# A change to a kernel

A Trainium2 kernel in raw Bass. Each change is traced through the code before it is run; then its result is given, and at the end why.

## The inputs

From the reference program:

~~~python
D_MODEL = 1024
BATCH = 1
SEQ = 256
DEPTH = 2
N_META = 16
BLOCK = 128
N_PAD = BLOCK - N_META
FOX_HEADS = 8
FOX_HEAD_DIM = D_MODEL // 16
FOX_WIDTH = FOX_HEADS * FOX_HEAD_DIM
GLA_HEADS = 4
GLA_WIDTH = D_MODEL // 2
GLA_DV = GLA_WIDTH // GLA_HEADS
GLA_DK = GLA_DV // 2
GLA_KWIDTH = GLA_HEADS * GLA_DK
GLA_GATE_RANK = 16
GLA_GATE_TEMP = 16.0
D_FF = ((8 * D_MODEL // 3 + 127) // 128) * 128
RMS_EPS = 1e-6
SPLIT_SIZES = (FOX_WIDTH, FOX_WIDTH, FOX_WIDTH, FOX_HEADS, GLA_KWIDTH, GLA_KWIDTH, GLA_WIDTH, GLA_GATE_RANK, GLA_WIDTH, D_MODEL, D_MODEL)
N_IN = 3 * FOX_WIDTH + FOX_HEADS + 2 * GLA_KWIDTH + 2 * GLA_WIDTH + GLA_GATE_RANK + 2 * D_MODEL
N_A_LAYERS = DEPTH // 2
N_B_LAYERS = DEPTH - N_A_LAYERS
MEM_TOKENS = 256
D_FF_2 = 2816
HEAD_DIM = 64
MEM_HEADS = 4
MEM_WIDTH = MEM_HEADS * HEAD_DIM
MLSTM_HEADS = 4
MLSTM_HEAD_DIM = 192
MLSTM_WIDTH = MLSTM_HEADS * MLSTM_HEAD_DIM
MLSTM_CHUNK = 128
CONV_WIDTH = 4
HEADS_PER_GROUP = 4
NUM_BUCKETS = 32
def setup_inputs(seed=0):
    out = dict(first_inputs(seed))
    for name, value in second_inputs(seed + 1).items():
        if name != "x":
            out[name + "_2"] = value
    return out
def setup_inputs(seed=0):
    import zlib
    import numpy as np
    out = dict(_drawn_inputs(seed))
    spreads = {}
    factors = {'g_gla_out': 2.799,
     'g_pre_ffn2': 3.656,
     'g_post_ffn2': 5.236,
     'ffn1_norm_2': 8.0,
     'ffn2_norm_2': 8.0,
     'mix_norm_2': 7.617,
     'mem_norm_2': 8.0,
     'mem_q_norm_2': 8.0,
     'mem_k_norm_2': 8.0,
     'a_h_norm_2': 41.966,
     'b_q_norm_2': 42.457,
     'kv_norm_2': 33.094,
     'kv_k_norm_2': 37.492,
     'rel_bias_2': 50.829}
    for name, (base, spread) in spreads.items():
        noise = np.random.default_rng([zlib.crc32(name.encode()), seed]).standard_normal(out[name].shape)
        drawn = base * np.exp(spread * noise) if base else spread * noise
        out[name] = __import__('jax').numpy.asarray(drawn.astype(out[name].dtype))
    for name, factor in factors.items():
        out[name] = (out[name] * factor).astype(out[name].dtype)
    return out
~~~

## The kernel

This version passes the check below. Parts that the changes do not touch are left out, as marked.

~~~python
import math
from contextlib import ExitStack
import numpy as np
import concourse.bass as bass
from concourse import mybir
F32 = mybir.dt.float32
F32R = mybir.dt.float32r
ALU = mybir.AluOpType
ACT = mybir.ActivationFunctionType
AX_X = mybir.AxisListType.X
P = 128
D = 1024
# ... lines 13 to 23 left out
LEAD = 4
AWAKE = 8
HEAD = 4
# ... lines 27 to 43 left out
TOK_TILES2 = [(0, 128), (128, 128)]
# ... lines 45 to 107 left out
W_IN_AT = dict(zip(("fq", "fk", "fv", "ff", "gq", "gk", "gv", "ga", "gr", "ma", "mb"), SPLIT_AT))
# ... lines 109 to 118 stand in the diff
LAST_BANK = (6, 7, 2, 3)
A_HEAD = [("ag", 0), ("aq", 0), ("av", 0), ("av", 1)]
A_ORDER = ([("aqk", 0), ("mkv", 0), ("aqk", 6), ("mkv", 2), ("aqk", 1), ("aqk", 7), ("aq", 1), ("mkv", 1), ("aqk", 2), ("mkv", 3), ("aqk", 8), ("av", 2),
# ... lines 122 to 125 left out
A_NORMS = [key for key in A_HEAD + A_ORDER if key[0] == "aq" or key[0] == "mkv" and key[1] < 2]
# ... lines 127 to 134 left out
A_NORM_BANK = (2, 7, 2, 7)
# ... lines 136 to 139 left out
def weights(IN):
    out = []
    def cols(key, wd, a, w=P, p=P):
# ... lines 143 to 173 left out
    a_slab = dict(aqk=lambda i: (wa, i * P, P), av=lambda i: (wa, 2 * ML_W + i * P, P), ao=lambda i: (wa, 3 * ML_W + i * P, P),
                  aq=lambda i: (wa, 4 * ML_W + 2 * ML_HEADS + i * P, P), mkv=lambda i: (IN["w_mem_kv_2"][0], i * P, P))
# ... lines 176 to 183 left out
    for name, l, s in B_HEAD + B_ORDER:
        cols((name, l, s), IN["b_w_q_2"][0] if name == "bq" else IN["w_mem_kv_2"][1], s * P)
    for d in range(KD):
        cols(("bo", 0, d), IN["b_w_out_2"][0], d * P)
    ffn2(7, "ffn2", 1)
# ... lines 189 to 195 stand in the diff
    for _ in main:
# ... lines 197 to 200 left out
        for _ in g:
# ... lines 202 to 206 left out
        self.nc, self.at = nc, base
    def take(self, name, *shape, dt=F32, rows=P):
        t = self.nc.alloc_sbuf_tensor_at(name, [rows] + list(shape), dt, offset=self.at)
        self.at += (4 * math.prod(shape) + 31) // 32 * 32
        assert self.at <= self.nc.sbuf_usable_end, (name, self.at)
        return t[tuple([slice(None)] * (1 + len(shape)))]
# ... lines 213 to 217 left out
def program(nc, IN, out):
    ctx = ExitStack()
    sems = {}
    def S(name):
        if name not in sems:
            sems[name] = ctx.enter_context(nc.semaphore(name))
        return sems[name]
    E, A, V, G, Y = nc.tensor, nc.scalar, nc.vector, nc.gpsimd, nc.sync
    plan = weights(IN)
    UNITS = len(plan)
    AT = {key: u for u, (key, *_) in enumerate(plan)}
# ... lines 229 to 232 left out
    fixed = Memory(nc, (nc.sbuf_base + 31) // 32 * 32)
# ... lines 234 to 241 left out
    gain1, gain2, gain3 = fixed.take("gain1", 108), fixed.take("gain2", 80), fixed.take("gain3", 54)
    eps = fixed.take("eps", 1)
    bf = fixed.take("bf", 2, rows=FOX_HEADS)
    gbias = fixed.take("gbias", 2, rows=4)
# ... lines 246 to 251 stand in the diff
    xs = start.take("xs", 3, D)
# ... lines 253 to 261 left out
    at = m1.take("at", GLA_HEADS, 2 * T1)
# ... lines 263 to 277 left out
    T = SEQ
# ... lines 279 to 292 left out
    a_km, a_qm = early.take("a_km", 4, T), early.take("a_qm", 2, T)
# ... lines 294 to 296 left out
    a_pp = [ma.take("a_pp0", T), ma.take("a_pp1", T), rst2[:, 0:T]]
    a_pt = [sqb[:, i, 0:T] for i in range(2)]
    assert ma.at <= f2.at
    ma.at = f2.at
    a_mp = ma.pair("a_mp", KD, T)
    xb = [ma.take(f"xb{i}", T + 4) for i in range(4)]
    vz, hz, hsq = ma.take("vz", 2, T), ma.take("hz", 2, T), ma.take("hsq", 2, T)
# ... lines 304 to 321 left out
    SSb = [mb.take(f"ssb{i}", 3 * T) for i in range(2)]
# ... lines 323 to 328 left out
    mb.at = f2.at
    bias = mb.take("bias", 12, T)
    ohb = mb.take("ohb", 1536)
    bsq = ohb.rearrange("p (a b) -> p a b", a=6)
# ... lines 333 to 336 left out
    b_pp, b_pt = [late.take(f"b_pp{i}", 2, T) for i in range(2)], [late.take(f"b_pt{i}", 2, T) for i in range(2)]
# ... lines 338 to 340 left out
    bank = [ctx.enter_context(nc.psum_tensor(f"bank{i}", [P, 512], F32)) for i in range(8)]
    def C(name):
        a, w = CONST_AT[name]
        return cst[:, a:a + w]
# ... lines 345 to 357 left out
        _, _, rows, a, w = plan[u]
        return t[0:rows, u % RING, 0:a * w].rearrange("p (a b) -> p a b", a=a)
    def flat(t, u):
        _, _, rows, a, w = plan[u]
# ... lines 362 to 395 left out
    MEM_UNITS = [(pair, i, t0, n, 2 * pair + hh, hh) for pair in range(2) for i, (t0, n) in enumerate(TOK_TILES2) for hh in range(2)]
    MEM_N = len(MEM_UNITS)
    B_UNITS_N = 2 * DIL_HEADS
# ... lines 399 to 406 stand in the diff
    B_BATCH_STEP = (0, 2, 3, 4, 6, 7)
# ... lines 408 to 411 left out
        pair, i, hh = n // 4, n // 2 % 2, n % 2
        return pair, i, hh, TOK_TILES2[i][0], TOK_TILES2[i][0] + P
    def mem_pair(m):
        return m // 2, m % 2, TOK_TILES2[m % 2][0]
    def b_raw(n):
        name, _, s = B_NORMS[n]
        return b_q[:, s, :] if name == "bq" else b_km[:, s, :]
    def sync_program():
# ... lines 420 to 424 left out
        for u, (key, pieces, rows, a, w) in enumerate(plan):
            if u in rest:
                c0, c1 = rest[u]
# ... lines 428 to 432 left out
        for n in range(4):
            i, c0 = n // 2, n % 2 * 512
# ... lines 435 to 439 left out
        def load(dst, src, sem="par"):
# ... lines 441 to 449 left out
        for c0 in (0, HD):
# ... lines 451 to 506 left out
    def tensor_program():
        c = Count()
        def mm(out_, lhsT, rhs, first, last):
            return E.matmul(out_, lhsT, rhs, start=first, stop=last, skip_group_check=True)
# ... lines 511 to 525 left out
        def stat(cols, b, after=None):
# ... lines 527 to 582 left out
        def project(key, x, M=P):
# ... lines 584 to 753 left out
        def mixer1(L):
# ... lines 755 to 849 left out
            def fox():
# ... lines 851 to 854 left out
                for i in range(FOX_N + 3):
# ... lines 856 to 872 left out
                    if 0 <= i - 3 < FOX_N:
                        pair, tl, t0, n, h, hh, W = units[i - 3]
# ... lines 875 to 886 left out
            for s in range(4):
                for name in MIX_OUT[L]:
                    u, o = AT[name, L, s], ofp if name == "fo" else ogp
                    for q in range(2):
# ... lines 891 to 895 left out
                        elif s == q == 0:
                            E.wait_ge(S("evac"), c.proj)
# ... lines 898 to 903 left out
            for d in range(HEAD, KD):
                u = AT["wo", L, d]
                E.wait_ge(S("m_free"), KD * L + 6 + d % 2 + 1)
                products(bank[d][:, 0:out_cols[1] - out_cols[0]], u, slab_cols(u, 0, P), xin(out_cols)).then_inc(S("used"), 1)
# ... lines 908 to 914 stand in the diff
                head_projects([(name, 0, i) for name, i in A_HEAD], x, FILL["a"])
                yield
                for name, i in A_ORDER:
                    if name == "mkv":
# ... lines 919 to 921 left out
                E.wait_ge(S("evac"), c.proj - 1)
# ... lines 923 to 946 left out
            def turns():
                for n, key in enumerate(A_VALUES):
# ... lines 949 to 951 left out
                    if c.tv > 0:
                        E.wait_ge(S("tv_c"), c.tv)
                    if c.turned > 0:
                        E.wait_ge(S("mem_c"), c.turned)
                    turn_values([vz[:, 0, :], vz[:, 1, :]], n % 2, TOK_TILES2, 6)
                    yield
            def norms():
                for n, key in enumerate(A_NORMS):
                    while c.step < A_STEP[key] + 2:
# ... lines 961 to 970 stand in the diff
                for h in range(ML_HEADS):
                    z = h % 2
                    sel = C("sel")[:, h * P:h * P + P]
                    while c.step < A_CELL_STEP[h]:
                        yield
# ... lines 976 to 982 stand in the diff
                    else:
                        E.wait_ge(S("a_w"), 2 * h)
                    if c.pairs > 0:
                        E.wait_ge(S("mem_o"), c.pairs)
# ... lines 987 to 1006 left out
                    def sums(o, lhs):
# ... lines 1008 to 1021 left out
            def memory():
                for i in range(MEM_N + 3):
                    while c.step < A_MEM_STEP + 3 * i // 2:
                        yield
# ... lines 1026 to 1032 stand in the diff
                    if 0 <= i - 2 < MEM_N:
                        g = i - 2
                        E.wait_ge(S("mem_p"), g + 1)
                        E.wait_ge(S("tv_c"), c.tv)
# ... lines 1037 to 1042 left out
                    if 0 <= i - 3 < MEM_N and i % 2 == 0:
                        E.wait_ge(S("mem_c"), i - 2)
                        E.wait_ge(S("a_w"), 2 * c.mub)
                        for g in (i - 4, i - 3):
                            pair, tl, t0, n, h, hh = MEM_UNITS[g]
# ... lines 1048 to 1061 left out
        def shared_kv():
# ... lines 1063 to 1072 left out
            def norms():
                while c.step < 2:
# ... lines 1075 to 1084 stand in the diff
                    while c.step < step:
                        yield
                    E.wait_ge(S("evac"), c.first + KV_ORDER.index(6 + i) + 1)
                    if c.tv > 0:
                        E.wait_ge(S("tv_c"), c.tv)
                    turn_values(kzb, i % 2, TOK_TILES2, 5)
                    yield
            weave(main(), [norms(), turns()], c)
        def mixer2b():
# ... lines 1094 to 1100 stand in the diff
                for i, key in enumerate(B_ORDER, HEAD):
                    if key[0] == "mkv":
                        E.wait_ge(S("mp_lo"), 2 * KD)
                    if i >= HEAD + 2:
                        E.wait_ge(S("evac"), c.proj - 1)
                    c.proj += 1
                    products(b_bank(i)[:, 0:T], AT[key], slab_cols(AT[key], 0, P), xm if key[0] == "mkv" else x).then_inc(S("used"), 1)
# ... lines 1108 to 1114 left out
                    yield
# ... lines 1116 to 1144 stand in the diff
                    for hh in range(2):
                        R = half_rows(hh)
                        m = mm(bank[hh][:, j * W:j * W + W], b_q[R, 2 * g + pair, t0:t0 + P], k_sh[R, 2 * g + pair, 0:W], True, True)
                        if g == groups[-1]:
                            m.then_inc(S("b_s"), 1)
            def dilated():
                for n in range(B_UNITS_N + 3):
                    while c.step < B_UNIT_STEP + n:
                        yield
                    if n in B_BATCH_STEP:
                        scores(B_BATCH_STEP.index(n))
                    if 0 <= n - 3 < B_UNITS_N and n % 2 == 0:
# ... lines 1157 to 1165 stand in the diff
                                for hh in range(2):
                                    v = (4 * g + 2 * pair + hh) * HD
                                    m = mm(b_outs(g)[half_rows(hh), t0:t0 + P], v_sh[:, k, v:v + HD],
# ... lines 1169 to 1180 left out
            def memory():
                for i in range(2 * MEM_PAIRS + 2):
                    while c.step < B_MEM_STEP + i:
                        yield
# ... lines 1185 to 1191 stand in the diff
                            E.wait_ge(S("mem_e"), MEM_N + 2 * m)
                        for hh in range(2):
                            R = half_rows(hh)
                            mm(bank[4 + hh][:, 0:T], b_q[R, 6 + pair, t0:t0 + P], b_km[R, pair, :], True, True).then_inc(S("mem_s"), 1)
                    if not odd and m > 0:
                        E.wait_ge(S("mem_d"), m)
                        if m == 1:
                            E.wait_ge(S("b_sb"), 2 * len(B_BATCHES))
# ... lines 1200 to 1205 left out
                    if odd and m > 0:
                        pair, tl, t0 = mem_pair(m - 1)
# ... lines 1208 to 1245 left out
    def scalar_program():
# ... lines 1247 to 1252 left out
        def own(ins):
            ins.then_inc(S("act"), 1)
            c.own += 1
        def wait_own():
            A.wait_ge(S("act"), c.own)
        def hi_until(n):
            while c.hi < min(n, UNITS):
                u = c.hi
                A.wait_ge(full[u % RING], full_at[u])
                if u >= RING:
                    A.wait_ge(S("used"), u - RING + 1)
                A.activation(flat(whi, u), flat(wraw, u), ACT.Copy).then_inc(S("hi"), 1)
                c.hi += 1
        def ahead(key):
            hi_until(AT[key] + 1 + LEAD)
        def squares(src, n, ready, part=range(KD)):
# ... lines 1269 to 1278 left out
        def rsqrt(dst, src, done):
            exp_ln()
            own(A.activation(dst, src, ACT.Ln, bias=eps[0:src.shape[0], :]))
            wait_own()
            A.activation(dst, dst, ACT.Exp, scale=-0.5).then_inc(S(done), 1)
        def stat(cols, b, dst=rst):
# ... lines 1285 to 1376 left out
        def turned(dst, tiles, tb, apart=False):
# ... lines 1378 to 1559 left out
        def mixer2a():
            tv0, hn0 = c.tv, c.hn
            taken = lambda key: c.first + A_TAKEN[key] + 1
            c.first = c.proj
            def tap(i):
                n = A_CONV.index(i)
                A.wait_ge(S("evac"), taken(("aqk", i)))
# ... lines 1567 to 1573 stand in the diff
                table[0] = "sigmoid"
# ... lines 1575 to 1618 left out
            def norms():
                for n, key in enumerate(A_NORMS):
# ... lines 1621 to 1627 stand in the diff
                while c.step < A_GATE_STEP:
# ... lines 1629 to 1633 left out
                A.activation(rowg[0:ML_HEADS, 3, :], rowg[0:ML_HEADS, 3, :], ACT.Exp, scale=-1.0).then_inc(S("a_em"), 1)
            def silus():
                for h in range(ML_HEADS):
# ... lines 1637 to 1641 left out
                    R = slice(r0, r0 + n)
# ... lines 1643 to 1678 left out
            def memory():
                for i in range(MEM_N + 3):
# ... lines 1681 to 1688 left out
                    if i < MEM_N:
                        z = i % 2
                        A.wait_ge(S("mem_nm"), i + 1)
# ... lines 1692 to 1698 stand in the diff
                        if tl == 1 and hh == 1:
# ... lines 1700 to 1708 left out
        def shared_kv():
            def square(s):
                A.wait_ge(S("evac"), c.first + KV_ORDER.index(s) + 1)
# ... lines 1712 to 1742 left out
            c.proj += 12
            c.hn_sq += 6
            hi_until(AT["g", 6, 0] + HEAD)
# ... lines 1746 to 1753 stand in the diff
                c.first = c.proj
                in_squares("b", cols2)
                hi_until(AT["bq", 0, 0] + HEAD + 1)
                stat(cols2, 7)
# ... lines 1758 to 1763 stand in the diff
                    yield
                for _ in range(B_IDLE):
                    yield
                for d in range(B_EARLY):
                    hi_until(AT["bo", 0, 0] + min(d + 1 + LEAD, RING))
                    yield
# ... lines 1770 to 1781 stand in the diff
                        yield
                    turned([b_vm[:, i, s * P:s * P + P] for i in range(2)], TOK_TILES2, 7)
            def dilated():
                for n in range(B_UNITS_N + 3):
                    while c.step < B_UNIT_STEP + n:
                        yield
                    for e in B_SCALES[n]:
# ... lines 1789 to 1792 left out
                        A.activation(dgb[z], C("flip"), ACT.Copy, scale=stat_a[:, 4 * z + 3:4 * z + 4]).then_inc(S("b_d"), 1)
# ... lines 1794 to 1803 left out
                    for e in exps:
                        z, W = e % 2, b_unit(e)[4]
# ... lines 1806 to 1819 left out
            def memory():
                for i in range(2 * MEM_PAIRS + 2):
# ... lines 1822 to 1824 left out
                    stats = (stat_b, cols_a)
# ... lines 1826 to 1837 left out
                    if not odd and m < MEM_PAIRS:
                        A.wait_ge(S("mem_nm"), MEM_N + m + 1)
                        if m == 0:
                            A.wait_ge(S("used"), AT["mkv", 1, 3] + 1)
                        elif m >= 2:
# ... lines 1843 to 1849 stand in the diff
                        if tl == 1:
# ... lines 1851 to 1864 left out
        c.hn_sq = 0
# ... lines 1866 to 1886 left out
    def vector_program():
        c = Count()
        def own(ins):
            ins.then_inc(S("dve"), 1)
            c.own += 1
        def wait_own():
            V.wait_ge(S("dve"), c.own)
        def lo_until(n):
            while c.lo < min(n, UNITS):
                u = c.lo
                V.wait_ge(S("hi"), u + 1)
                V.tensor_tensor(flat(wlo, u), flat(wraw, u), flat(whi, u).bitcast(F32), ALU.subtract).then_inc(lo_ready[u % RING], 1)
                c.lo += 1
        def ahead(key):
            lo_until(AT[key] + LEAD)
# ... lines 1902 to 1907 left out
        def rsqrt(dst, src, done, eps=EPS):
            u = ry[0:src.shape[0], 0:src.shape[1]]
            own(V.scalar_tensor_tensor(u, src, eps, dst, ALU.add, ALU.mult))
            wait_own()
            own(V.scalar_tensor_tensor(u, u, -0.5, dst, ALU.mult, ALU.mult))
            wait_own()
            V.scalar_tensor_tensor(dst, u, 1.5, dst, ALU.add, ALU.mult).then_inc(S(done), 1)
        def stat(cols, b, dst=rst):
# ... lines 1916 to 1958 left out
        def ffn(F, nxt):
# ... lines 1960 to 1981 left out
            for j in range(NF):
# ... lines 1983 to 1991 left out
                if F == 0 and j == 5:
# ... lines 1993 to 1995 left out
                    own(V.tensor_copy(gain1[:, 16:108], bank[6][0:P, 272:364]))
                    wait_own()
                    for a in (16, 80):
# ... lines 1999 to 2004 stand in the diff
# ... lines 2005 to 2072 left out
                        V.tensor_tensor(zb[i % 2][:, 0:w], b[:, 0:w], scaled, ALU.mult).then_inc(S("evac"), 1)
                    else:
                        V.tensor_copy(zb[i % 2][:, 0:w], b[:, 0:w]).then_inc(S("evac"), 1)
# ... lines 2076 to 2092 left out
                V.tensor_tensor(rst2[0:GATE_RANK, :], b[0:GATE_RANK, 0:T1], rst[0:GATE_RANK, :], ALU.mult).then_inc(S("evac"), 1)
                b = took(("gq", L, 0))
                V.scalar_tensor_tensor(gq[:, 0, :], b[:, 0:T1], GLA_DK ** -0.5, rst, ALU.mult, ALU.mult).then_inc(S("evac"), 1)
                b = took(("gq", L, 1))
                V.scalar_tensor_tensor(gq[:, 1, :], b[:, 0:T1], GLA_DK ** -0.5, rst, ALU.mult, ALU.mult).then_inc(S("evac"), 1)
                for q in range(2):
                    b = took(("gk", L, q))
                    V.tensor_tensor(gk[:, q, :], b[:, 0:T1], rst, ALU.mult).then_inc(S("evac"), 1)
# ... lines 2101 to 2111 left out
                    V.scalar_tensor_tensor(dst[64:128, 2 * s + 1, a0:a1], b[64:128, 0:a1 - a0], scale, rst[64:128, a0:a1], ALU.mult, ALU.mult).then_inc(S("evac"), 1)
# ... lines 2113 to 2139 left out
                    V.tensor_tensor(gr[:, i, q0:q1], b[:, 0:q1 - q0], rst[:, q0:q1], ALU.mult).then_inc(S("evac"), 1)
# ... lines 2141 to 2146 left out
                    V.tensor_tensor(smh[:, i, q0:q1], b[:, 0:q1 - q0], rst[:, q0:q1], ALU.mult).then_inc(S("evac"), 1)
# ... lines 2148 to 2313 left out
        def mixer2a():
            H4 = slice(0, ML_HEADS)
            rs = rst[:, N_META:T1]
            hn0 = c.hn
            ci, cf, mu, em = (rowg[H4, x, :] for x in range(4))
            def take(name, i):
                b = took((name, 0, i))
                if name == "aqk":
                    n = A_CONV.index(i)
                    if n >= 4:
                        V.wait_ge(S("a_conv"), n - 3)
                    ins = V.tensor_tensor(xb[n % 4][:, 3:3 + T], b[:, 0:T], rs, ALU.mult)
                elif name == "ao":
# ... lines 2327 to 2336 stand in the diff
                        if n >= 2:
                            V.wait_ge(S("tv_t"), c.tv - 1)
                        c.tv += 1
                    if name == "mkv":
                        ins = V.tensor_copy(dst, b[:, 0:T])
                    else:
                        ins = V.tensor_tensor(dst, b[:, 0:T], rst[:, N_META:T1], ALU.mult)
                ins.then_inc(S("evac"), 1)
# ... lines 2345 to 2357 left out
                V.tensor_tensor(cf, b[32:36, 0:T], rst[H4, N_META:T1], ALU.mult).then_inc(S("evac"), 1)
# ... lines 2359 to 2410 left out
            def convs():
                for n, i in enumerate(A_CONV):
# ... lines 2413 to 2417 left out
                    for j in range(1, 4):
                        ins = V.scalar_tensor_tensor(y, xb[n % 4][:, j:j + T], gain3[:, 6 + 12 * j + i:7 + 12 * j + i], y, ALU.mult, ALU.add)
# ... lines 2420 to 2426 left out
            def norms():
                for n, key in enumerate(A_NORMS):
                    while c.step < A_STEP[key] + 3:
# ... lines 2430 to 2446 stand in the diff
                for h in range(ML_HEADS):
# ... lines 2448 to 2476 left out
                    for q, (i, r0, n) in enumerate(A_PIECES[h]):
                        R = slice(r0, r0 + n)
                        ins = V.scalar_tensor_tensor(cell[i][R], bank[3][R, q * T:q * T + T], gain3[R, i:i + 1], tmp[R, 1, :], ALU.mult, ALU.mult)
                    ins.then_inc(S("a_cn"), 1)
            def memory():
                for i in range(MEM_N + 3):
                    while c.step < A_MEM_STEP + 3 * i // 2:
                        yield
                    if 0 <= i - 1 < MEM_N:
# ... lines 2486 to 2488 left out
                        own(V.reciprocal(rd, den))
                        wait_own()
                        V.tensor_scalar(a_pp[g % 3], a_pp[g % 3], rd, None, ALU.mult).then_inc(S("mem_p"), 1)
# ... lines 2492 to 2500 stand in the diff
                            to_lo(a_hm[1][:, pair, :], bank[7][:, 0:T], a_hm[0][:, pair, :], "mem_oh", pair + 1).then_inc(S("mem_o"), 1)
# ... lines 2502 to 2509 left out
        def add_out(d, key, nxt, banks):
            V.wait_ge(S("used"), AT[key] + 1)
            V.tensor_tensor(hT[:, d, N_META:T1], bank[banks[d]][:, 0:T], hT[:, d, N_META:T1], ALU.add).then_inc(S("h"), 1)
# ... lines 2513 to 2518 left out
                V.tensor_tensor(kraw[:, s, :], b[:, 0:T], rs, ALU.mult).then_inc(S("evac"), 1)
# ... lines 2520 to 2535 left out
                        V.tensor_tensor(kzb[s % 2], b[:, 0:T], rs, ALU.mult).then_inc(S("evac"), 1)
# ... lines 2537 to 2547 left out
                    V.scalar_tensor_tensor(k_sh[:, i, :], kraw[:, i, :], gain2[:, 77:78], ksq[:, i, :], ALU.mult, ALU.mult).then_inc(S("hn_out"), 1)
# ... lines 2549 to 2554 left out
        def mixer2b():
            hn0 = c.hn
            rs = rst[:, N_META:T1]
            def take(i):
                name, _, s = key = (B_HEAD + B_ORDER)[i]
                V.wait_ge(S("used"), AT[key] + 1)
                b = b_bank(i)[:, 0:T]
                c.proj += 1
                if name == "bq" and s < 6:
                    back = b_raw(i).rearrange("p (a t) -> p a t", a=2)[:, :, ::-1]
                    ins = V.tensor_tensor(back, b.rearrange("p (a t) -> p a t", a=2), rs.rearrange("p (a t) -> p a t", a=2), ALU.mult)
                elif name == "bq":
                    ins = V.tensor_tensor(b_raw(i), b, rs, ALU.mult)
                else:
                    ins = V.tensor_copy(b_raw(i) if i < len(B_NORMS) else b_vz[:, s % 2, :], b)
                ins.then_inc(S("evac"), 1)
            def main():
                begin(HEAD)
                add_squares(T, range(1, 8))
                lo_until(AT["bq", 0, 0] + HEAD + 1)
# ... lines 2575 to 2583 stand in the diff
                    yield
                for d in range(B_EARLY):
                    lo_until(AT["bo", 0, 0] + min(d + LEAD, RING))
                    yield
# ... lines 2588 to 2613 stand in the diff
                V.wait_ge(S("b_sb"), added)
                own(V.reduce_max(mx, SSb[hh][:, 0:3 * W], AX_X))
                wait_own()
                V.tensor_scalar(nm, mx, -1.0, None, ALU.mult).then_inc(S("b_nm"), 1)
# ... lines 2618 to 2643 left out
            def memory():
                for i in range(2 * MEM_PAIRS + 2):
# ... lines 2646 to 2648 left out
                    stats = (stat_b, cols_a)[m % 2]
                    if odd and m < MEM_PAIRS:
                        V.wait_ge(S("mem_e"), MEM_N + 2 * m + 2)
# ... lines 2652 to 2661 stand in the diff
                            to_lo(b_hm[1][:, pair, :], bank[7][:, 0:T], b_hm[0][:, pair, :], "mem_oh", 2 + pair + 1).then_inc(S("mem_o"), 1)
# ... lines 2663 to 2670 left out
        def turn_rows(k):
            V.wait_ge(S("turn"), k + 1)
            V.tensor_copy(hT[:, k, :], bank[4 + k % 4][:, 0:T1]).then_inc(S("turned"), 1)
# ... lines 2674 to 2719 left out
~~~

## The check

Each version is built for the chip and then run in the instruction-level simulator with its race detector on. The run must end, and the outputs must be finite and agree with the reference within bounds. A version can fail by a data race, a semaphore race, a deadlock, NaN or inf, wrong values, a read of memory that it has not written, or a refusal by the build. The simulator fills memory that was never written with NaN and refuses most reads of bytes that still belong to an earlier tile.

## Change 1, to the kernel above

~~~diff
--- before.py
+++ after.py
@@ -109,10 +109,10 @@
 B_HEAD = [("bq", 0, s) for s in (0, 2, 4, 1)]
 B_ORDER = [("bq", 0, 3), ("bq", 0, 5), ("mkv", 1, 0), ("bq", 0, 6), ("mkv", 1, 1), ("bq", 0, 7), ("mkv", 1, 2), ("mkv", 1, 3)]
 B_NORMS = (B_HEAD + B_ORDER)[0:10]
-B_NORM_AT, B_NORM_STEP = (2, 2, 2, 3, 4, 5, 6, 7, 8, 9), (2, 3, 3, 4, 4, 5, 6, 7, 8, 9)
-B_NORM_BANK, B_NORM_AFTER = (2, 3, 6, 7, 3, 6, 7, 7, 7, 7), (0, 0, 0, 0, 2, 3, 4, 7, 8, 9)
-B_UNIT_STEP, B_MEM_STEP, B_TURN_STEP = 4, 10, 11
-B_IDLE, B_EARLY = 5, 4
+B_GROUPS = [(0, (0, 1, 2)), (12, (3, 4, 5)), (None, (6,)), (24, (7,)), (None, (8,)), (28, (9,))]
+B_GROUP_AT, B_GROUP_STEP = (2, 4, 5, 6, 7, 8), (1, 4, 5, 6, 7, 8)
+B_UNIT_STEP, B_MEM_STEP, B_TURN_STEP = 3, 10, 10
+B_IDLE, B_EARLY = 4, 4
 B_ROW_AT = (4, 6, 8)
 B_BANK = (0, 2, 3, 6, 1, 4, 5, 7)
 RES_AT = (6, 8, 10, 12)
@@ -189,7 +189,7 @@
     return out
 class Count:
     def __init__(self):
-        self.own = self.hi = self.lo = self.proj = self.norm = self.ls = self.tv = self.hn = self.step = self.sums = self.turned = self.pairs = self.mub = 0
+        self.own = self.hi = self.lo = self.proj = self.norm = self.ls = self.tv = self.hn = self.step = self.sums = self.turned = self.pairs = self.mub = self.out = 0
         self.first, self.banks = 0, 2
 def weave(main, sides, count):
     count.step = 0
@@ -246,6 +246,7 @@
     tab = fixed.take("tab", 12, rows=BUCKETS + 1)
     stat_a, stat_b, cols_a = fixed.take("stat_a", 8), fixed.take("stat_b", 8), fixed.take("cols_a", 8)
     wau = fixed.take("wau", DEPTH, GLA_KW, rows=GATE_RANK)
+    rq = fixed.take("rq", 32)
     BASE = (fixed.at + 127) // 128 * 128
     start = Memory(nc, BASE)
     g1, g2, g3 = (start.take(n, P) for n in ("g1", "g2", "g3"))
@@ -399,8 +400,10 @@
     MEM_PAIRS = MEM_N // 2
     def b_bank(i):
         return bank[i if i < HEAD else HEAD + i % 2]
-    def b_norm_bank(n):
-        return bank[B_NORM_BANK[n]][:, 0:T]
+    def query_scale(at, pair, tile, hh):
+        c0 = at + 4 * pair + 2 * tile + hh
+        return rq[:, c0:c0 + 1]
+    HALVES = slice(63, 65)
     def half_rows(hh):
         return slice(64 * hh, 64 * hh + 64)
     B_BATCHES = [(0, 0, range(3)), (0, 1, range(2)), (0, 1, range(2, 3)), (1, 0, range(3)), (1, 1, range(2)), (1, 1, range(2, 3))]
@@ -908,7 +911,7 @@
         def mixer2a():
             x = xin(cols2)
             xm = lambda k, part: a_mp[part][:, k, :]
-            tv0, hn0 = c.tv, c.hn
+            tv0, hn0, out0 = c.tv, c.hn, c.out
             taken = lambda key: c.first + A_TAKEN[key] + 1
             def main():
                 c.banks = 6
@@ -961,10 +964,16 @@
                         yield
                     E.wait_ge(S("hn_sq"), hn0 + n + 1)
                     if n > 1:
-                        E.wait_ge(S("hn_out"), hn0 + n - 1)
+                        E.wait_ge(S("hn_rs"), hn0 + n - 1)
                     if c.mub > 0:
                         E.wait_ge(S("a_w"), 2 * c.mub)
-                    mm(bank[A_NORM_BANK[n]][:, 0:T], C("mean64"), hsq[:, n % 2, :], True, True).then_inc(S("hn_ms"), 1)
+                    if key[0] == "aq":
+                        for tile in range(2):
+                            m = mm(bank[A_NORM_BANK[n]][:, 2 * tile:2 * tile + 2], hsq[:, n % 2, tile * P:tile * P + P], C("mean64")[:, HALVES], True, True)
+                    else:
+                        m = mm(bank[A_NORM_BANK[n]][:, 0:T], C("mean64"), hsq[:, n % 2, :], True, True)
+                        c.out += 1
+                    m.then_inc(S("hn_ms"), 1)
                     c.hn += 1
                     yield
             def cells():
@@ -976,7 +985,7 @@
                     if h == 0:
                         E.wait_ge(S("a_mu"), 1)
                         E.wait_ge(S("evac"), c.first + 6)
-                        E.wait_ge(S("hn_out"), hn0 + 2)
+                        E.wait_ge(S("hn_rs"), hn0 + 2)
                         for i, (c0, n) in enumerate(TOK_TILES2):
                             m = E.transpose(bank[5][:, 4 * i:4 * i + 4], rowg[0:ML_HEADS, 0, c0:c0 + n], ident[0:4, 0:4])
                         m.then_inc(S("a_ct"), 1)
@@ -1026,7 +1035,7 @@
                     if i < MEM_N:
                         pair, tl, t0, n, h, hh = MEM_UNITS[i]
                         if i == 0:
-                            E.wait_ge(S("hn_out"), hn0 + 4)
+                            E.wait_ge(S("hn_out"), out0 + 2)
                         else:
                             E.wait_ge(S("mem_e"), i)
                         mm(bank[2][:, 0:T], a_qm[:, pair, t0:t0 + n], a_km[:, h, :], True, True).then_inc(S("mem_s"), 1)
@@ -1075,10 +1084,10 @@
                     yield
                 for i in range(6):
                     E.wait_ge(S("hn_sq"), c.hn + 1)
-                    if c.hn >= 2:
-                        E.wait_ge(S("hn_out"), c.hn - 1)
+                    E.wait_ge(S("hn_rs"), c.hn - 1)
                     mm(bank[6 + i % 2][:, 0:T], C("mean64"), ksq[:, i, :], True, True).then_inc(S("hn_ms"), 1)
                     c.hn += 1
+                    c.out += 1
                     yield
             def turns():
                 for i, step in enumerate(KV_TURN):
@@ -1094,7 +1103,7 @@
             x = xin(cols2)
             xm = lambda k, part: b_mp[part][:, k, :]
             xo = lambda k, part: hd[part][:, k, :] if k < 6 else b_hm[part][:, k - 6, :]
-            hn0, tv0 = c.hn, c.tv
+            hn0, tv0, out0 = c.hn, c.tv, c.out
             def main():
                 head_projects(B_HEAD, x, FILL["b"])
                 yield
@@ -1116,29 +1125,34 @@
                 yield
                 yield
             def norms():
-                for n in range(len(B_NORMS)):
-                    while c.step < B_NORM_AT[n]:
-                        yield
-                    E.wait_ge(S("hn_sq"), hn0 + n + 1)
-                    if n == 0:
-                        E.wait_ge(S("evac"), c.first + HEAD)
-                    if B_NORM_AFTER[n] > 0:
-                        E.wait_ge(S("hn_out"), hn0 + B_NORM_AFTER[n])
-                    mm(b_norm_bank(n), C("mean64"), bsq[:, n % 6, :], True, True).then_inc(S("hn_ms"), 1)
-                    c.hn += 1
+                for q, (at, members) in enumerate(B_GROUPS):
+                    while c.step < B_GROUP_AT[q]:
+                        yield
+                    E.wait_ge(S("hn_sq"), hn0 + members[-1] + 1)
+                    if q == 0:
+                        E.wait_ge(S("evac"), c.first + 1)
+                    else:
+                        E.wait_ge(S("hn_rs"), hn0 + q)
+                    if at is None:
+                        m = mm(bank[7][:, 0:T], C("mean64"), bsq[:, members[0] % 6, :], True, True)
+                    else:
+                        for j, n in enumerate(members):
+                            for tile in range(2):
+                                m = mm(bank[7][:, 4 * j + 2 * tile:4 * j + 2 * tile + 2], bsq[:, n % 6, tile * P:tile * P + P], C("mean64")[:, HALVES], True, True)
+                    m.then_inc(S("hn_ms"), 1)
             def turns():
                 for s in range(2):
                     while c.step < B_TURN_STEP + s:
                         yield
                     E.wait_ge(S("evac"), c.first + 10 + s + 1)
-                    E.wait_ge(S("hn_out"), hn0 + len(B_NORMS))
+                    E.wait_ge(S("hn_rs"), hn0 + len(B_GROUPS))
                     E.wait_ge(S("tv_c"), c.tv)
                     turn_values([b_vz[:, 0, :], b_vz[:, 1, :]], s, TOK_TILES2, 7)
             def scores(b):
                 pair, i, groups = B_BATCHES[b]
                 t0 = TOK_TILES2[i][0]
                 W = t0 + P
-                E.wait_ge(S("hn_out"), hn0 + (3, 6)[pair])
+                E.wait_ge(S("evac"), c.first + (3, 6)[pair])
                 if b > 0:
                     E.wait_ge(S("b_sb"), 2 * b)
                 for j, g in enumerate(groups):
@@ -1157,9 +1171,7 @@
                         pair, i, _, t0, W = b_unit(n - 3)
                         ns = i + 1
                         E.wait_ge(S("b_c"), n - 2)
-                        if n == 4:
-                            E.wait_ge(S("hn_out"), hn0 + 6)
-                        elif i == 0:
+                        if pair == 1 and i == 0:
                             E.wait_ge(S("b_out"), 3)
                         for g in range(3):
                             for k in range(ns):
@@ -1185,7 +1197,7 @@
                     m, odd = i // 2, i % 2
                     if not odd and m < MEM_PAIRS:
                         pair, tl, t0 = mem_pair(m)
-                        E.wait_ge(S("hn_out"), hn0 + 8 + 2 * pair)
+                        E.wait_ge(S("hn_out"), out0 + 1 + pair)
                         if m == 0:
                             E.wait_ge(S("evac"), c.first + 12)
                         else:
@@ -1567,7 +1579,8 @@
                 A.activation(a_qk[:, i, :], xb[n % 4][:, 0:T], ACT.Copy, scale=gain3[:, 6 + i:7 + i]).then_inc(S("a_tap"), 1)
             def squared(key):
                 A.wait_ge(S("evac"), taken(key))
-                A.activation(hsq[:, c.hn_sq % 2, :], hz[:, c.hn_sq % 2, :], ACT.Square).then_inc(S("hn_sq"), 1)
+                src = a_qm[:, key[1], :] if key[0] == "aq" else hz[:, key[1], :]
+                A.activation(hsq[:, c.hn_sq % 2, :], src, ACT.Square).then_inc(S("hn_sq"), 1)
                 c.hn_sq += 1
             def sigmoids(a):
                 A.wait_ge(S("evac"), taken(("ao", a + 2)))
@@ -1621,7 +1634,10 @@
                     while c.step < A_STEP[key] + 2:
                         yield
                     A.wait_ge(S("hn_ms"), hn0 + n + 1)
-                    rsqrt(hsq[:, n % 2, :], bank[A_NORM_BANK[n]][:, 0:T], "hn_rsq")
+                    if key[0] == "aq":
+                        rsqrt(rq[:, 24 + 4 * key[1]:28 + 4 * key[1]], bank[A_NORM_BANK[n]][:, 0:4], "hn_rsq")
+                    else:
+                        rsqrt(hsq[:, n % 2, :], bank[A_NORM_BANK[n]][:, 0:T], "hn_rsq")
                     c.hn += 1
                     yield
             def gates():
@@ -1692,7 +1708,8 @@
                         if i >= 3:
                             A.wait_ge(S("mem_t"), i - 2)
                         exp_ln()
-                        A.activation(a_pp[i % 3], bank[2][:, 0:T], ACT.Exp, bias=stat_b[:, 4 * z + 1:4 * z + 2],
+                        pair, tl, t0, n, h, hh = MEM_UNITS[i]
+                        A.activation(a_pp[i % 3], bank[2][:, 0:T], ACT.Exp, bias=stat_b[:, 4 * z + 1:4 * z + 2], scale=query_scale(24, pair, tl, hh),
                                      accum_out=stat_b[:, 4 * z + 2:4 * z + 3]).then_inc(S("mem_e"), 1)
                     if 0 <= i - 3 < MEM_N:
                         pair, tl, t0, n, h, hh = MEM_UNITS[i - 3]
@@ -1746,8 +1763,6 @@
         def mixer2b():
             hn0 = c.hn
             def square(n):
-                if n >= 6:
-                    A.wait_ge(S("hn_out"), hn0 + n - 5)
                 A.wait_ge(S("evac"), c.first + n + 1)
                 A.activation(bsq[:, n % 6, :], b_raw(n), ACT.Square).then_inc(S("hn_sq"), 1)
             def main():
@@ -1758,6 +1773,7 @@
                 A.wait_ge(S("bias_out"), 16 * 3)
                 for n in range(HEAD):
                     square(n)
+                hi_until(AT["bq", 0, 0] + HEAD + 3)
                 yield
                 for i, key in enumerate(B_ORDER, HEAD):
                     ahead(key)
@@ -1770,12 +1786,14 @@
                 yield
                 yield
             def norms():
-                for n in range(len(B_NORMS)):
-                    while c.step < B_NORM_AT[n]:
-                        yield
-                    A.wait_ge(S("hn_ms"), hn0 + n + 1)
-                    rsqrt(bsq[:, n % 6, :], b_norm_bank(n), "hn_rsq")
-                    c.hn += 1
+                for q, (at, members) in enumerate(B_GROUPS):
+                    while c.step < B_GROUP_STEP[q]:
+                        yield
+                    A.wait_ge(S("hn_ms"), hn0 + q + 1)
+                    if at is None:
+                        rsqrt(bsq[:, members[0] % 6, :], bank[7][:, 0:T], "hn_rsq")
+                    else:
+                        rsqrt(rq[:, at:at + 4 * len(members)], bank[7][:, 0:4 * len(members)], "hn_rsq")
             def turns():
                 for s in range(2):
                     while c.step < B_TURN_STEP + s:
@@ -1843,7 +1861,8 @@
                             A.wait_ge(S("mem_t"), MEM_N + m - 1)
                         exp_ln()
                         for hh in range(2):
-                            A.activation(b_pp[m % 2][:, hh, :], bank[4 + hh][:, 0:T], ACT.Exp, bias=stats[m % 2][:, 2 + hh:3 + hh],
+                            pair, tl, t0 = mem_pair(m)
+                            A.activation(b_pp[m % 2][:, hh, :], bank[4 + hh][:, 0:T], ACT.Exp, bias=stats[m % 2][:, 2 + hh:3 + hh], scale=query_scale(24, pair, tl, hh),
                                          accum_out=stats[m % 2][:, 4 + hh:5 + hh]).then_inc(S("mem_e"), 1)
                     if odd and m > 0:
                         pair, tl, t0 = mem_pair(m - 1)
@@ -1999,6 +2018,9 @@
                         own(V.tensor_scalar(gain1[:, a:a + 16], gain1[:, a:a + 16], 0.5, None, ALU.mult))
                     own(V.tensor_scalar(gain2[:, 72:74], gain2[:, 72:74], HD ** -0.5, None, ALU.mult))
                     own(V.tensor_scalar(gain2[:, 76:77], gain2[:, 76:77], HD ** -0.5, None, ALU.mult))
+                    wait_own()
+                    own(V.tensor_tensor(gain2[:, 74:76], gain2[:, 74:76], gain2[:, 72:74], ALU.mult))
+                    own(V.tensor_tensor(gain2[:, 77:78], gain2[:, 77:78], gain2[:, 76:77], ALU.mult))
                 if F == 4 and 6 <= j < 10:
                     q = j - 6
                     V.wait_ge(S("mem_turn"), q + 1)
@@ -2327,10 +2349,7 @@
                     ins = V.tensor_tensor(a_og[:, i, :], b[:, 0:T], rs, ALU.mult)
                 else:
                     if (name, i) in A_NORMS:
-                        n = A_NORMS.index((name, i))
-                        dst = hz[:, n % 2, :]
-                        if n >= 2:
-                            V.wait_ge(S("hn_out"), hn0 + n - 1)
+                        dst = a_qm[:, i, :] if name == "aq" else hz[:, i, :]
                     else:
                         n = A_VALUES.index((name, i))
                         dst = vz[:, n % 2, :]
@@ -2430,17 +2449,17 @@
                         yield
                     V.wait_ge(S("hn_rsq"), hn0 + n + 1)
                     V.wait_ge(S("evac"), c.first + A_TAKEN[key] + 1)
-                    rsqrt(hsq[:, n % 2, :], bank[A_NORM_BANK[n]][:, 0:T], "hn_rs")
-                    V.wait_ge(S("hn_rs"), hn0 + n + 1)
-                    g = 72 if key[0] == "aq" else 74
                     if key[0] == "aq":
-                        ins = V.scalar_tensor_tensor(a_qm[:, key[1], :], hz[:, n % 2, :], gain2[:, g:g + 1], hsq[:, n % 2, :], ALU.mult, ALU.mult)
+                        rsqrt(rq[:, 24 + 4 * key[1]:28 + 4 * key[1]], bank[A_NORM_BANK[n]][:, 0:4], "hn_rs")
+                        V.wait_ge(S("hn_rs"), hn0 + n + 1)
                     else:
+                        rsqrt(hsq[:, n % 2, :], bank[A_NORM_BANK[n]][:, 0:T], "hn_rs")
+                        V.wait_ge(S("hn_rs"), hn0 + n + 1)
                         for hh in range(2):
                             R = slice(64 * hh, 64 * hh + 64)
-                            ins = V.scalar_tensor_tensor(a_km[R, 2 * key[1] + hh, :], hz[R, n % 2, :], gain2[R, g:g + 1], hsq[R, n % 2, :],
+                            ins = V.scalar_tensor_tensor(a_km[R, 2 * key[1] + hh, :], hz[R, key[1], :], gain2[R, 74:75], hsq[R, n % 2, :],
                                                          ALU.mult, ALU.mult)
-                    ins.then_inc(S("hn_out"), 1)
+                        ins.then_inc(S("hn_out"), 1)
                     c.hn += 1
                     yield
             def cells():
@@ -2492,9 +2511,12 @@
                     if i < MEM_N:
                         mx, nm = (stat_b[:, 4 * (i % 2) + y:4 * (i % 2) + y + 1] for y in range(2))
                         V.wait_ge(S("mem_s"), i + 1)
+                        if i == 0:
+                            V.wait_ge(S("hn_rs"), hn0 + 4)
+                        pair, tl, t0, n, h, hh = MEM_UNITS[i]
                         own(V.reduce_max(mx, bank[2][:, 0:T], AX_X))
                         wait_own()
-                        V.tensor_scalar(nm, mx, -1.0, None, ALU.mult).then_inc(S("mem_nm"), 1)
+                        V.scalar_tensor_tensor(nm, mx, -1.0, query_scale(24, pair, tl, hh), ALU.mult, ALU.mult).then_inc(S("mem_nm"), 1)
                     if 0 <= i - 3 < MEM_N:
                         pair, tl, t0, n, h, hh = MEM_UNITS[i - 3]
                         if tl == 1 and hh == 1:
@@ -2575,9 +2597,10 @@
                 stat(cols2, 7)
                 for i in range(HEAD):
                     take(i)
+                lo_until(AT["bq", 0, 0] + HEAD + 3)
                 yield
                 for i, key in enumerate(B_ORDER, HEAD):
-                    ahead(key)
+                    lo_until(AT[key] + min(i - HEAD + 3, LEAD))
                     take(i)
                     yield
                 for _ in range(B_IDLE):
@@ -2588,26 +2611,32 @@
                 yield
                 yield
             def norms():
-                for n, (name, _, s) in enumerate(B_NORMS):
-                    while c.step < B_NORM_STEP[n]:
-                        yield
-                    V.wait_ge(S("hn_rsq"), hn0 + n + 1)
-                    V.wait_ge(S("evac"), c.first + n + 1)
-                    rsqrt(bsq[:, n % 6, :], b_norm_bank(n), "hn_rs")
-                    V.wait_ge(S("hn_rs"), hn0 + n + 1)
-                    g = 75 if name == "mkv" else 76 if s < 6 else 73
-                    V.scalar_tensor_tensor(b_raw(n), b_raw(n), gain2[:, g:g + 1], bsq[:, n % 6, :], ALU.mult, ALU.mult).then_inc(S("hn_out"), 1)
-                    c.hn += 1
+                for q, (at, members) in enumerate(B_GROUPS):
+                    while c.step < B_GROUP_STEP[q]:
+                        yield
+                    V.wait_ge(S("hn_rsq"), hn0 + q + 1)
+                    if at is None:
+                        n = members[0]
+                        rsqrt(bsq[:, n % 6, :], bank[7][:, 0:T], "hn_rs")
+                        V.wait_ge(S("hn_rs"), hn0 + q + 1)
+                        V.wait_ge(S("evac"), c.first + n + 1)
+                        V.scalar_tensor_tensor(b_raw(n), b_raw(n), gain2[:, 75:76], bsq[:, n % 6, :], ALU.mult, ALU.mult).then_inc(S("hn_out"), 1)
+                    else:
+                        rsqrt(rq[:, at:at + 4 * len(members)], bank[7][:, 0:4 * len(members)], "hn_rs")
+                        V.wait_ge(S("hn_rs"), hn0 + q + 1)
             def add_bias(b):
                 pair, i, groups = B_BATCHES[b]
-                W, g0, n = TOK_TILES2[i][0] + P, groups[0], len(groups)
+                W = TOK_TILES2[i][0] + P
                 if b == 0:
                     V.wait_ge(S("bias_in"), 16 * 12)
                 V.wait_ge(S("b_s"), 2 * b + 2)
+                V.wait_ge(S("hn_rs"), hn0 + pair + 1)
                 for hh in range(2):
                     h = 2 * pair + hh
-                    V.tensor_tensor(SSb[hh][:, g0 * W:(g0 + n) * W].rearrange("p (g w) -> p g w", g=n), bank[hh][:, 0:n * W].rearrange("p (g w) -> p g w", g=n),
-                                    bias[:, 4 * g0 + h:4 * (g0 + n - 1) + h + 1:4, T - W:T], ALU.add).then_inc(S("b_sb"), 1)
+                    for j, g in enumerate(groups):
+                        ins = V.scalar_tensor_tensor(SSb[hh][:, g * W:g * W + W], bank[hh][:, j * W:j * W + W], query_scale(12 * pair, g, i, hh),
+                                                     bias[:, 4 * g + h, T - W:T], ALU.mult, ALU.add)
+                    ins.then_inc(S("b_sb"), 1)
                     yield hh
             def greatest(hh, W, added):
                 mx, nm = (stat_a[:, 4 * hh + y:4 * hh + y + 1] for y in range(2))
@@ -2652,10 +2681,13 @@
                         V.reciprocal(stats[:, 6:8], stats[:, 4:6]).then_inc(S("mem_r"), 1)
                     if not odd and m < MEM_PAIRS:
                         V.wait_ge(S("mem_s"), MEM_N + 2 * m + 2)
+                        if m % 2 == 0:
+                            V.wait_ge(S("hn_rs"), hn0 + 4 + m)
                         for hh in range(2):
                             own(V.reduce_max(stats[:, hh:hh + 1], bank[4 + hh][:, 0:T], AX_X))
                         wait_own()
-                        V.tensor_scalar(stats[:, 2:4], stats[:, 0:2], -1.0, None, ALU.mult).then_inc(S("mem_nm"), 1)
+                        c0 = 24 + 2 * m
+                        V.scalar_tensor_tensor(stats[:, 2:4], stats[:, 0:2], -1.0, rq[:, c0:c0 + 2], ALU.mult, ALU.mult).then_inc(S("mem_nm"), 1)
                     if odd and m > 0:
                         pair, tl, t0 = mem_pair(m - 1)
                         if tl == 1:
~~~

### Trace

1. Hunks in order.
 - Constants: `B_NORM_*` becomes `B_GROUPS`, with members (0,1,2), (3,4,5), (6), (7), (8), (9). The unit step goes 4→3, the turn step 11→10 and idle 5→4.
 - `Count` gains `out`. `rq` is a fixed tile, 32 fp32 wide (128 bytes per partition). `query_scale` and `HALVES` are new.
 - Tensor, mixer2a: aq statistics become [128,2] products. Waits move from `hn_out` to `hn_rs`. The memory wait becomes `out0 + 2`.
 - Tensor, shared_kv: `hn_rs` with `c.hn - 1`, and `c.out` counts.
 - Tensor, mixer2b: grouped statistics in bank 7. Scores wait on `evac`, and the `n == 4` wait is removed.
 - Scalar: squares read `a_qm`. rsqrt goes into `rq`. Exp takes `scale=`. The wait in `square(n)` is removed, and `hi_until` is extended.
 - Vector: gains 72:74 and 76 are folded into 74:76 and 77. The `hn_out` wait in take is removed. Bias is added with the scale, and the negated maxima are scaled.

2. Statistic layout. The product has `lhsT = bsq[:, n % 6, tile*P:tile*P+P]` and rhs `mean64[:, 63:65]`. The output is 128 tokens by 2 columns. `mean64` also serves as the 128×128 per-head mean, so columns 63 and 64 belong to halves 0 and 1. Columns `4*j + 2*tile + half` match `at + 4*pair + 2*tile + hh`. Group 0 holds s=0,2,4, which scores read as `2*g + pair` with pair 0. Group 1 holds s=1,3,5 with at=12, and the read is `12*pair`. Items 7 and 9 are s=6,7 at 24 and 28, and the memory reads `6 + pair`. The dilated queries are stored reversed within each 128 tokens. Statistics and scores both take their columns from that same stored tile, so scale row and score row agree.

3. Algebra. A score row is multiplied by its query's scale. The query gain is per head dimension, so it can be moved onto the key: 74:76 times 72:74, and 77 times 76. `HD ** -0.5` is already in 72:74 and 76, so it enters once. A `wait_own()` stands between the half-gain writes and the products. The scale is positive, so `-max*scale` is the maximum of the scaled row. The dilated bias is added after scaling, and the maximum is taken from SSb. Each operand form is legal: [P,1] fp32 scalars, and one PSUM input per Vector instruction.

4. Counters in mixer2a. A_NORMS is aq0, mkv0, aq1, mkv1. `hn_ms`, `hn_rsq` and `hn_rs` rise by 4, `hn_out` by 2, and Tensor `c.out` by 2. shared_kv adds 6 to each, giving hn 10 and out 8. In mixer2b `hn_rs` runs 11 to 16 and `hn_out` 9 to 10. Memory pair 0 waits for `8+1` and pair 1 for `8+2`, the two mkv groups. The first shared_kv wait is `hn_rs >= 3`, already reachable. Whether mixer1 uses these semaphores is in lines left out.

5. Could `hsq` be overwritten too soon in mixer2a? Square 3 writes `hsq[:, 1]`, last read by Vector's mkv0 product. The old wait in take was Vector waiting for `hn_out >= hn0+2`, which Vector itself increments. For the passing version to run, norm 1 must therefore stand before take(mkv1) in Vector's order, and the A steps are unchanged. Scalar waits for that take's `evac`. The Trainium skill ("PSUM — Partial Sum Buffer") says Vector's queue is strict FIFO and that engine-attached updates fire on completion. It does not state in-order completion for Vector in so many words, but the kernel leans on it already: both `a_km` halves are published by one increment. Square 2 on `hsq[:, 0]` closes likewise: norm 0 on Vector comes after `hn_rsq`, hence after `hn_ms`, the end of Tensor's read.

6. Is `a_qm` ready for Tensor? The take writes it with `evac`, Scalar waits `evac` then posts `hn_sq`, and Tensor waits `hn_sq`. Bank 2 at the first memory score: norm 2 was its last user, and `hn_out` of mkv1 follows it on Vector. The write of `a_qm` now comes earlier, at the head. What `early` overlays is left out. Projections continued after the old write as well, so the projection input is not under it.

7. Could `bsq` be overwritten in mixer2b? Slots 0,1,2 are reused by squares 6,7,8. Scalar reaches group 0 at step 1 and waits `hn_ms`, before main's item 4. Square 9 reuses slot 3. Group 1 is handled at step 4, before item 7. Both orders close without the removed wait.

8. Does group 0 deadlock? Scalar and Vector block at step 1, while Tensor issues group 0 at step 2, after product 4. Product 4 needs hi and lo of unit base+4. `hi_until(base + HEAD + 3)` and `lo_until(base + HEAD + 3)` both stand before that yield and cover units to base+6. Group 0 needs `hn_sq` 13, from head squares already issued, and `evac` first+1. Vector at item 4 asks lo only to base+7. At item 5 it asks base+9, which Scalar's `ahead` at item 4 supplies. Group 1 at step 4 follows product 6, covered by base+6. Product 6 waits `evac` first+5, which is take(4), before Vector's step 2. This closes.

9. Bank 7 holds every statistic. Group 0 follows `evac` first+1, which comes after Vector's stat read. Group q waits `hn_rs` 10+q, so both readers are done. Turns wait for 16. Every product has start and stop, so cleared bits harm nothing.

10. Scores. Batch 0 waits `evac` first+3, so banks 0 and 1 are drained. Batch 3 waits first+6. `k_sh` was written earlier on Vector than those takes. `add_bias` waits `hn_rs` 11 or 12, set by Vector's own norms at steps 1 and 4, before unit work for those pairs. Slices `g*W` and `j*W` match the old layout. Dropping the `n == 4` wait leaves the output banks. Old statistics 6 to 9 used bank 7 without being in that wait, so the outputs lie elsewhere, and the new statistics never touch them. `b_outs` is left out.

11. Memory in mixer2b: m=0 waits `hn_rs` 14, groups 0 to 3, with item 7 among them; m=2 waits 16. Scalar reads `rq` after `mem_nm`, which follows those waits. `c0 = 24 + 2*m` equals `24 + 4*pair + 2*tl`.

12. No fault is found. The riskiest new access is Scalar's square into `hsq[:, 1]` without the `hn_out` wait. It is closed by `A.wait_ge(S("evac"), taken(key))` together with Vector's queue order. Remaining doubt lies in the left-out overlays under `a_qm` and in the shifted unit steps. The forecast is a pass.

Verdict before the run: it passes the check (chance of passing: 79 in 100).

### Result

The version passed the check. It also gave the right result on a Trainium2 chip.

## Why change 1 passed

A near version failed with a data race:

~~~text
RaceCondition: Single-core race (core 0)
WRITE(ry_57) without proper synchronization with prior op READ(ry_57) which is DVE instruction #1934, but this WRITE is only synchronized with DVE instructions through #1933.
Prior Instruction I-31125 : DVE TensorScalarPtr wait:S[dve]>=278 out=[dt.float32@rq_72_set+28:[[32, 128], [1, 4]]] in=[dt.float32@ry_57_set:[[272, 128], [1, 4]], 1.5, dt.float32@rq_72_set+28:[[32, 128], [1, 4]]] op0=AluOpType.add reverse0=False op1=AluOpType.mult reverse1=False apply_transpose=False is_tensor_scalar_addr=False is_scalar_tensor_tensor=True is_tensor_tensor_scan=False negate_second_output=False  update:S[hn_rs]++1
[cut]
~~~

From that version to this one:

~~~diff
--- before.py
+++ after.py
@@ -2452,4 +2452,5 @@
                     if key[0] == "aq":
                         rsqrt(rq[:, 24 + 4 * key[1]:28 + 4 * key[1]], bank[A_NORM_BANK[n]][:, 0:4], "hn_rs")
+                        V.wait_ge(S("hn_rs"), hn0 + n + 1)
                     else:
                         rsqrt(hsq[:, n % 2, :], bank[A_NORM_BANK[n]][:, 0:T], "hn_rs")
@@ -2623,4 +2624,5 @@
                     else:
                         rsqrt(rq[:, at:at + 4 * len(members)], bank[7][:, 0:4 * len(members)], "hn_rs")
+                        V.wait_ge(S("hn_rs"), hn0 + q + 1)
             def add_bias(b):
                 pair, i, groups = B_BATCHES[b]
~~~

The easiest place to break was the Vector scratch tile `ry`, shared by every Vector `rsqrt`. Its last instruction reads `u`, a slice of `ry`, and increments only `done`, not `dve`. The next `rsqrt` starts by writing `u`, with no wait of its own. The helper's two `wait_own()` calls do not cover that last read.

Before the change, `V.wait_ge(S("hn_rs"), ...)` followed each of these norm calls, because the normalised data were written next. A query norm now stops at its `rq` columns and has no such consumer. The wait could look needless, but it still orders the `ry` read before the next `ry` write.

The near version lacks exactly these waits in both query branches. The prior op in the message reads `ry_57`, writes `rq_72_set+28` and updates `S[hn_rs]`. Offset 28 is `24 + 4*key[1]` for `("aq", 1)`, and also the `at` of the group `(28, (9,))`. The first is the likelier: after the group, Vector's `memory` waits for `hn_rs` at `hn0 + 4 + m` with m = 2, which is that group's count, while `norms` in `mixer2a` has no such wait. The writer is not printed; it is likely the first op of the next `rsqrt`, for `("mkv", 1)`. The rule, that a Vector write after an earlier Vector instruction's read of the same bytes needs proper synchronization, comes from the message. The grouped branch regains its wait too, but there Tensor waits `hn_rs` at `hn0 + q` before each later group, so the next group's `rsqrt` is already ordered through `hn_ms` and `hn_rsq`; removing that wait alone was not run. Whether the overlap would give wrong data on a chip was not run.

The trace in hindsight. The forecast was right, but the trace did not close the decisive risk: no step mentions `ry`, the helper's shared scratch.

Step 12 named the square into `hsq[:, 1]` as riskiest; the near version broke on `ry`.

Step 6 is false in part: "The write of `a_qm` now comes earlier, at the head". Only `("aq", 0)` is in `A_HEAD`; `("aq", 1)` is in `A_ORDER`. Step 3 has a slip of sign: `-max*scale` is the negated maximum of the scaled row, which is what the bias of Exp needs.

Steps 7 and 8 rest on how `weave` numbers its steps, and steps 5 and 7 on the order of norms and takes, which lies partly in left-out lines. The pass settles the overlays under `a_qm`, the output banks and the shifted steps for this version.

To carry over. When a change makes a helper's result go unread right after the call, check whether the completion wait that followed it also protects the helper's shared scratch. Compare the last read of that scratch with the next call's first write.
